# RMS-norm sum of squares: from a GpSimd fold of square tiles to four accumulating TensorE groups at every norm

A Trainium2 kernel in raw Bass, reviewed for correctness before it was run.

## The reference

~~~python
import jax, jax.numpy as jnp
from jax import lax
import numpy as np
import math
D_MODEL = 2048
BATCH = 1
SEQ = 256
DEPTH = 2
CHUNK = 64
QBLOCK = 128
N_A_LAYERS = DEPTH // 2
N_B_LAYERS = DEPTH - N_A_LAYERS
EXPAND = 2
W_A = EXPAND * D_MODEL
POOL_WINDOWS = (2, 4, 8, 16)
N_POOL_GROUPS = len(POOL_WINDOWS)
G_A = W_A // N_POOL_GROUPS
N_HEADS = 16
QK_NOPE = 128
QK_ROPE = 64
QK_HEAD = QK_NOPE + QK_ROPE
V_HEAD = 128
KV_LORA = 512
Q_LORA = 512
W_B = N_HEADS * V_HEAD
ROPE_THETA = 10000.0
EPS = 1e-6
def rmsnorm(x, g):
    x32 = x.astype(jnp.float32)
    r = x32 * lax.rsqrt(jnp.mean(x32 * x32, axis=-1, keepdims=True) + EPS)
    return (r * g.astype(jnp.float32)).astype(x.dtype)
def rope_tables(positions):
    inv = ROPE_THETA ** (-jnp.arange(0, QK_ROPE, 2, dtype=jnp.float32) / QK_ROPE)
    ang = positions.astype(jnp.float32)[..., None] * inv
    return jnp.cos(ang), jnp.sin(ang)
def apply_rope(t, cos, sin):
    c = cos[:, :, None, :].astype(t.dtype)
    s = sin[:, :, None, :].astype(t.dtype)
    t1, t2 = t[..., : QK_ROPE // 2], t[..., QK_ROPE // 2:]
    return jnp.concatenate([t1 * c - t2 * s, t2 * c + t1 * s], axis=-1)
def qk_norm_rope(t, g, cos, sin):
    t = rmsnorm(t, g)
    return jnp.concatenate([t[..., :QK_NOPE], apply_rope(t[..., QK_NOPE:], cos, sin)], axis=-1)
def causal_mean_pool(u, w):
    B, S, C = u.shape
    u32 = u.astype(jnp.float32)
    c0 = jnp.concatenate([jnp.zeros((B, 1, C), jnp.float32), jnp.cumsum(u32, axis=1)], axis=1)
    padded = jnp.pad(c0, ((0, 0), (w - 1, 0), (0, 0)))
    window_sum = c0[:, 1:] - padded[:, :S]
    count = jnp.minimum(jnp.arange(1, S + 1, dtype=jnp.float32), float(w))
    return (window_sum / count[None, :, None]).astype(u.dtype)
def pool_mixer_layer(x, norm_g, w_in, w_group, scale, w_out):
    B, S, _ = x.shape
    h = rmsnorm(x, norm_g)
    proj = h @ w_in
    u, gate = proj[..., :W_A], proj[..., W_A:]
    u = u.reshape(B, S, N_POOL_GROUPS, G_A)
    pooled = jnp.stack(
        [causal_mean_pool(u[:, :, gi], w) - u[:, :, gi] for gi, w in enumerate(POOL_WINDOWS)],
        axis=2)
    y = jnp.einsum('bsgc,gcd->bsgd', pooled, w_group).reshape(B, S, W_A) * scale
    y = y * jax.nn.silu(gate)
    return x + y @ w_out
def shared_kv(x, kv_norm_g, kv_w_a, kv_latent_g, kv_w_b, k_norm_g, cos, sin):
    B, S, _ = x.shape
    h = rmsnorm(x, kv_norm_g)
    ckv = h @ kv_w_a
    c, k_rope = ckv[..., :KV_LORA], ckv[..., KV_LORA:]
    c = rmsnorm(c, kv_latent_g)
    kv = (c @ kv_w_b).reshape(B, S, N_HEADS, QK_NOPE + V_HEAD)
    k_nope, v = kv[..., :QK_NOPE], kv[..., QK_NOPE:]
    k_rope = jnp.broadcast_to(k_rope[:, :, None, :], (B, S, N_HEADS, QK_ROPE))
    k = qk_norm_rope(jnp.concatenate([k_nope, k_rope], axis=-1), k_norm_g, cos, sin)
    return k, v
def chunk_causal_attention(q, k, v):
    S = q.shape[1]
    scale = QK_HEAD ** -0.5
    outs = []
    for i in range(S // QBLOCK):
        q0, k_end = i * QBLOCK, (i + 1) * QBLOCK
        s = jnp.einsum('bqhd,bkhd->bhqk', q[:, q0:k_end], k[:, :k_end],
                       preferred_element_type=jnp.float32) * scale
        q_chunk = (q0 + jnp.arange(QBLOCK)) // CHUNK
        k_chunk = jnp.arange(k_end) // CHUNK
        mask = k_chunk[None, :] <= q_chunk[:, None]
        s = jnp.where(mask[None, None], s, -1e30)
        p = jax.nn.softmax(s, axis=-1).astype(v.dtype)
        outs.append(jnp.einsum('bhqk,bkhd->bqhd', p, v[:, :k_end]))
    return jnp.concatenate(outs, axis=1)
def mla_layer(x, k, v, norm_g, w_in, q_latent_g, w_q_b, q_norm_g, w_out, cos, sin):
    B, S, _ = x.shape
    h = rmsnorm(x, norm_g)
    proj = h @ w_in
    q_lat, gate = proj[..., :Q_LORA], proj[..., Q_LORA:]
    q = (rmsnorm(q_lat, q_latent_g) @ w_q_b).reshape(B, S, N_HEADS, QK_HEAD)
    q = qk_norm_rope(q, q_norm_g, cos, sin)
    o = chunk_causal_attention(q, k, v).reshape(B, S, W_B)
    return x + (o * jax.nn.silu(gate)) @ w_out
def first_inputs(seed: int = 0) -> dict:
    key = jax.random.key(seed)
    ks = jax.random.split(key, 24)
    f32 = jnp.float32
    def w(k, shape, fan_in):
        return jax.random.normal(k, shape, f32) * (fan_in ** -0.5)
    def gain(k, shape):
        return 1.0 + 0.02 * jax.random.normal(k, shape, f32)
    x = jax.random.normal(ks[0], (BATCH, SEQ, D_MODEL), f32)
    offsets = jax.random.randint(ks[1], (BATCH,), 0, 64, dtype=jnp.int32) * CHUNK
    positions = (offsets[:, None] + jnp.arange(SEQ, dtype=jnp.int32)[None, :]).astype(jnp.int32)
    return {
        "x": x,
        "positions": positions,
        "a_norm_g": gain(ks[2], (N_A_LAYERS, D_MODEL)),
        "a_w_in": w(ks[3], (N_A_LAYERS, D_MODEL, 2 * W_A), D_MODEL),
        "a_w_group": w(ks[4], (N_A_LAYERS, N_POOL_GROUPS, G_A, G_A), G_A),
        "a_scale": gain(ks[5], (N_A_LAYERS, W_A)),
        "a_w_out": w(ks[6], (N_A_LAYERS, W_A, D_MODEL), W_A),
        "kv_norm_g": gain(ks[7], (D_MODEL,)),
        "kv_w_a": w(ks[8], (D_MODEL, KV_LORA + QK_ROPE), D_MODEL),
        "kv_latent_g": gain(ks[9], (KV_LORA,)),
        "kv_w_b": w(ks[10], (KV_LORA, N_HEADS * (QK_NOPE + V_HEAD)), KV_LORA),
        "k_norm_g": gain(ks[11], (QK_HEAD,)),
        "b_norm_g": gain(ks[12], (N_B_LAYERS, D_MODEL)),
        "b_w_in": w(ks[13], (N_B_LAYERS, D_MODEL, Q_LORA + W_B), D_MODEL),
        "b_q_latent_g": gain(ks[14], (N_B_LAYERS, Q_LORA)),
        "b_w_q_b": w(ks[15], (N_B_LAYERS, Q_LORA, N_HEADS * QK_HEAD), Q_LORA),
        "b_q_norm_g": gain(ks[16], (N_B_LAYERS, QK_HEAD)),
        "b_w_out": w(ks[17], (N_B_LAYERS, W_B, D_MODEL), W_B),
    }
def first_block(x, positions, a_norm_g, a_w_in, a_w_group, a_scale, a_w_out,
              kv_norm_g, kv_w_a, kv_latent_g, kv_w_b, k_norm_g,
              b_norm_g, b_w_in, b_q_latent_g, b_w_q_b, b_q_norm_g, b_w_out):
    cos, sin = rope_tables(positions)
    k = v = None
    for layer in range(DEPTH):
        if layer < N_A_LAYERS:
            x = pool_mixer_layer(x, a_norm_g[layer], a_w_in[layer], a_w_group[layer],
                                 a_scale[layer], a_w_out[layer])
        else:
            if layer == N_A_LAYERS:
                k, v = shared_kv(x, kv_norm_g, kv_w_a, kv_latent_g, kv_w_b, k_norm_g, cos, sin)
            j = layer - N_A_LAYERS
            x = mla_layer(x, k, v, b_norm_g[j], b_w_in[j], b_q_latent_g[j], b_w_q_b[j],
                          b_q_norm_g[j], b_w_out[j], cos, sin)
    return x
DEPTH_2 = 1
HEAD_DIM = 64
A_HEADS = 16
A_KV_HEADS = 2
WINDOW = 128
BLOCK = 128
B_HEADS = 16
KV_RANK = 256
IDX_HEADS = 16
IDX_DIM = 64
TOPK_MAX = 256
NUM_BUCKETS = 32
MAX_DISTANCE = 128
D_FF = 5632
CONV_WIDTH = 3
NEG_INF = -1e30
IDX_SCALE = IDX_DIM ** -0.5 * IDX_HEADS ** -0.5
MIX_WIDTH = (A_HEADS + B_HEADS) * HEAD_DIM
A_Q = A_HEADS * HEAD_DIM
A_KV = A_KV_HEADS * HEAD_DIM
B_Q = B_HEADS * HEAD_DIM
I_Q = IDX_HEADS * IDX_DIM
IN_WIDTH = A_Q + 2 * A_KV + B_Q + KV_RANK + I_Q + IDX_DIM + IDX_HEADS
SPLIT_POINTS = (
    A_Q,
    A_Q + A_KV,
    A_Q + 2 * A_KV,
    A_Q + 2 * A_KV + B_Q,
    A_Q + 2 * A_KV + B_Q + KV_RANK,
    A_Q + 2 * A_KV + B_Q + KV_RANK + I_Q,
    A_Q + 2 * A_KV + B_Q + KV_RANK + I_Q + IDX_DIM,
)
def rms_norm(x, g):
    xf = x.astype(jnp.float32)
    y = xf * lax.rsqrt(jnp.mean(xf * xf, axis=-1, keepdims=True) + EPS)
    return (y * g.astype(jnp.float32)).astype(x.dtype)
def rel_bucket(dist):
    n = jnp.maximum(dist, 0)
    max_exact = NUM_BUCKETS // 2
    nf = jnp.maximum(n, 1).astype(jnp.float32)
    large = max_exact + (jnp.log(nf / max_exact) / math.log(MAX_DISTANCE / max_exact)
                         * (NUM_BUCKETS - max_exact)).astype(jnp.int32)
    large = jnp.minimum(large, NUM_BUCKETS - 1)
    return jnp.where(n < max_exact, n, large)
def swa_attention(q, k, v, sinks, rel_table):
    Bsz, T, H, D = q.shape
    nblk = T // BLOCK
    G = H // A_KV_HEADS
    qb = q.reshape(Bsz, nblk, BLOCK, A_KV_HEADS, G, D)
    pad = ((0, 0), (BLOCK, 0), (0, 0), (0, 0))
    kp = jnp.pad(k, pad).reshape(Bsz, nblk + 1, BLOCK, A_KV_HEADS, D)
    vp = jnp.pad(v, pad).reshape(Bsz, nblk + 1, BLOCK, A_KV_HEADS, D)
    kb = jnp.concatenate([kp[:, :-1], kp[:, 1:]], axis=2)
    vb = jnp.concatenate([vp[:, :-1], vp[:, 1:]], axis=2)
    s = jnp.einsum('bnqkgd,bnskd->bnkgqs', qb, kb).astype(jnp.float32) * (D ** -0.5)
    i = jnp.arange(BLOCK, dtype=jnp.int32)[:, None]
    j = jnp.arange(2 * BLOCK, dtype=jnp.int32)[None, :]
    dist = i + BLOCK - j
    in_window = (dist >= 0) & (dist < WINDOW)
    key_pos = jnp.arange(nblk, dtype=jnp.int32)[:, None, None] * BLOCK - BLOCK + j[None]
    valid = in_window[None] & (key_pos >= 0)
    bias = jnp.transpose(rel_table[rel_bucket(dist)], (2, 0, 1))
    bias = bias.reshape(A_KV_HEADS, G, BLOCK, 2 * BLOCK).astype(jnp.float32)
    s = jnp.where(valid[None, :, None, None], s + bias[None, None], NEG_INF)
    sink = sinks.astype(jnp.float32).reshape(A_KV_HEADS, G)[None, None, :, :, None, None]
    m = jnp.maximum(jnp.max(s, axis=-1, keepdims=True), sink)
    e = jnp.exp(s - m)
    p = e / (jnp.sum(e, axis=-1, keepdims=True) + jnp.exp(sink - m))
    o = jnp.einsum('bnkgqs,bnskd->bnqkgd', p.astype(v.dtype), vb)
    return o.reshape(Bsz, T, H * D)
def dsa_attention(q, c_kv, w_uk, w_uv, q_idx, k_idx, w_idx, rel_table):
    Bsz, T, H, D = q.shape
    nblk = T // BLOCK
    topk = min(TOPK_MAX, T // 4)
    scale = D ** -0.5
    key_pos = jnp.arange(T, dtype=jnp.int32)
    def one_block(blk):
        start = blk * BLOCK
        qpos = start + jnp.arange(BLOCK, dtype=jnp.int32)
        qi = lax.dynamic_slice_in_dim(q_idx, start, BLOCK, axis=1)
        wi = lax.dynamic_slice_in_dim(w_idx, start, BLOCK, axis=1)
        qb = lax.dynamic_slice_in_dim(q, start, BLOCK, axis=1)
        dots = jnp.einsum('bqhd,bsd->bqhs', qi, k_idx).astype(jnp.float32)
        index_score = jnp.einsum('bqh,bqhs->bqs', wi.astype(jnp.float32),
                                 jax.nn.relu(dots)) * IDX_SCALE
        causal = key_pos[None, :] <= qpos[:, None]
        index_score = jnp.where(causal[None], index_score, NEG_INF)
        _, sel = lax.top_k(index_score, topk)
        c_sel = jax.vmap(lambda ck, ix: ck[ix])(c_kv, sel)
        q_lat = jnp.einsum('bqhd,hrd->bqhr', qb, w_uk)
        s = jnp.einsum('bqhr,bqkr->bqhk', q_lat, c_sel).astype(jnp.float32) * scale
        dist = qpos[None, :, None] - sel
        bias = jnp.moveaxis(rel_table[rel_bucket(dist)], -1, 2).astype(jnp.float32)
        s = jnp.where((dist >= 0)[:, :, None, :], s + bias, NEG_INF)
        p = jax.nn.softmax(s, axis=-1).astype(c_sel.dtype)
        o_lat = jnp.einsum('bqhk,bqkr->bqhr', p, c_sel)
        o = jnp.einsum('bqhr,hrd->bqhd', o_lat, w_uv)
        return o.reshape(Bsz, BLOCK, H * D)
    out = lax.map(one_block, jnp.arange(nblk, dtype=jnp.int32))
    return jnp.transpose(out, (1, 0, 2, 3)).reshape(Bsz, T, H * D)
def conv_ffn(h, w_up, conv_w, conv_b, w_down):
    u, g = jnp.split(h @ w_up, 2, axis=-1)
    u = lax.conv_general_dilated(
        u, conv_w[:, None, :], window_strides=(1,), padding=((CONV_WIDTH - 1, 0),),
        dimension_numbers=('NWC', 'WIO', 'NWC'), feature_group_count=D_FF) + conv_b
    return (jax.nn.silu(u) * g) @ w_down
def second_inputs(seed: int = 0) -> dict:
    key = jax.random.key(seed)
    ks = jax.random.split(key, 20)
    f32 = jnp.float32
    nrm = lambda k, shape, s: jax.random.normal(k, shape, f32) * s
    return {
        "x": nrm(ks[0], (BATCH, SEQ, D_MODEL), 1.0),
        "c": nrm(ks[1], (BATCH, D_MODEL), 1.0),
        "w_mod": nrm(ks[2], (DEPTH_2, D_MODEL, 6 * D_MODEL), D_MODEL ** -0.5),
        "b_mod": nrm(ks[3], (DEPTH_2, 6 * D_MODEL), 0.02),
        "norm_attn": 1.0 + nrm(ks[4], (DEPTH_2, D_MODEL), 0.02),
        "w_in": nrm(ks[5], (DEPTH_2, D_MODEL, IN_WIDTH), D_MODEL ** -0.5),
        "attn_sinks": nrm(ks[6], (DEPTH_2, A_HEADS), 0.5),
        "kv_norm": 1.0 + nrm(ks[7], (DEPTH_2, KV_RANK), 0.02),
        "w_uk": nrm(ks[8], (DEPTH_2, B_HEADS, KV_RANK, HEAD_DIM), KV_RANK ** -0.5),
        "w_uv": nrm(ks[9], (DEPTH_2, B_HEADS, KV_RANK, HEAD_DIM), KV_RANK ** -0.5),
        "rel_bias": nrm(ks[10], (NUM_BUCKETS, A_HEADS + B_HEADS), 0.3),
        "w_out": nrm(ks[11], (DEPTH_2, MIX_WIDTH, D_MODEL), MIX_WIDTH ** -0.5),
        "norm_ffn": 1.0 + nrm(ks[12], (DEPTH_2, D_MODEL), 0.02),
        "w_up": nrm(ks[13], (DEPTH_2, D_MODEL, 2 * D_FF), D_MODEL ** -0.5),
        "conv_w": nrm(ks[14], (DEPTH_2, CONV_WIDTH, D_FF), CONV_WIDTH ** -0.5),
        "conv_b": nrm(ks[15], (DEPTH_2, D_FF), 0.02),
        "w_down": nrm(ks[16], (DEPTH_2, D_FF, D_MODEL), D_FF ** -0.5),
        "norm_final": 1.0 + nrm(ks[17], (D_MODEL,), 0.02),
    }
def second_block(x, c, w_mod, b_mod, norm_attn, w_in, attn_sinks, kv_norm, w_uk, w_uv,
              rel_bias, w_out, norm_ffn, w_up, conv_w, conv_b, w_down, norm_final):
    Bsz, T, _ = x.shape
    rel_a = rel_bias[:, :A_HEADS]
    rel_b = rel_bias[:, A_HEADS:]
    c_act = jax.nn.silu(c)
    for l in range(DEPTH_2):
        mod = c_act @ w_mod[l] + b_mod[l]
        sh1, sc1, g1, sh2, sc2, g2 = [m[:, None, :] for m in jnp.split(mod, 6, axis=-1)]
        h = rms_norm(x, norm_attn[l]) * (1.0 + sc1) + sh1
        qa, ka, va, qb, ckv, qi, ki, wi = jnp.split(h @ w_in[l], SPLIT_POINTS, axis=-1)
        qa = qa.reshape(Bsz, T, A_HEADS, HEAD_DIM)
        ka = ka.reshape(Bsz, T, A_KV_HEADS, HEAD_DIM)
        va = va.reshape(Bsz, T, A_KV_HEADS, HEAD_DIM)
        qb = qb.reshape(Bsz, T, B_HEADS, HEAD_DIM)
        ckv = rms_norm(ckv, kv_norm[l])
        qi = qi.reshape(Bsz, T, IDX_HEADS, IDX_DIM)
        out_a = swa_attention(qa, ka, va, attn_sinks[l], rel_a)
        out_b = dsa_attention(qb, ckv, w_uk[l], w_uv[l], qi, ki, wi, rel_b)
        mix = jnp.concatenate([out_a, out_b], axis=-1) @ w_out[l]
        x = x + g1 * mix
        h = rms_norm(x, norm_ffn[l]) * (1.0 + sc2) + sh2
        x = x + g2 * conv_ffn(h, w_up[l], conv_w[l], conv_b[l], w_down[l])
    return rms_norm(x, norm_final)
def setup_inputs(seed=0):
    out = dict(first_inputs(seed))
    for name, value in second_inputs(seed + 1).items():
        if name != "x":
            out[name + "_2"] = value
    return out
def reference(
    x, positions, a_norm_g, a_w_in, a_w_group, a_scale, a_w_out, kv_norm_g, kv_w_a, kv_latent_g,
    kv_w_b, k_norm_g, b_norm_g, b_w_in, b_q_latent_g, b_w_q_b, b_q_norm_g, b_w_out, c_2,
    w_mod_2, b_mod_2, norm_attn_2, w_in_2, attn_sinks_2, kv_norm_2, w_uk_2, w_uv_2, rel_bias_2,
    w_out_2, norm_ffn_2, w_up_2, conv_w_2, conv_b_2, w_down_2, norm_final_2,
):
    x = first_block(
        x, positions, a_norm_g, a_w_in, a_w_group, a_scale, a_w_out, kv_norm_g, kv_w_a,
        kv_latent_g, kv_w_b, k_norm_g, b_norm_g, b_w_in, b_q_latent_g, b_w_q_b, b_q_norm_g,
        b_w_out,
    )
    return second_block(
        x, c_2, w_mod_2, b_mod_2, norm_attn_2, w_in_2, attn_sinks_2, kv_norm_2, w_uk_2, w_uv_2,
        rel_bias_2, w_out_2, norm_ffn_2, w_up_2, conv_w_2, conv_b_2, w_down_2, norm_final_2,
    )
_drawn_inputs = setup_inputs
def setup_inputs(seed=0):
    import zlib
    import numpy as np
    out = dict(_drawn_inputs(seed))
    spreads = {}
    factors = {'a_norm_g': 3.294,
     'a_scale': 4.562,
     'kv_norm_g': 8.0,
     'kv_latent_g': 8.0,
     'k_norm_g': 8.0,
     'b_norm_g': 8.0,
     'b_q_latent_g': 8.0,
     'b_q_norm_g': 8.0,
     'norm_attn_2': 17.196,
     'attn_sinks_2': 64.0,
     'kv_norm_2': 64.0,
     'norm_ffn_2': 33.792,
     'conv_b_2': 62.104,
     'norm_final_2': 7.812,
     'b_mod_2': 3.54,
     'rel_bias_2': 8.0}
    for name, (base, spread) in spreads.items():
        noise = np.random.default_rng([zlib.crc32(name.encode()), seed]).standard_normal(out[name].shape)
        drawn = base * np.exp(spread * noise) if base else spread * noise
        out[name] = __import__('jax').numpy.asarray(drawn.astype(out[name].dtype))
    for name, factor in factors.items():
        out[name] = (out[name] * factor).astype(out[name].dtype)
    return out
~~~

## The kernel before

This version passed the check below.

Parts that the change does not touch are left out, as marked.

~~~python
from contextlib import ExitStack, contextmanager
import numpy as np
import concourse.bass as bass
from concourse import mybir
F32 = mybir.dt.float32
F32R = mybir.dt.float32r
I32 = mybir.dt.int32
ALU = mybir.AluOpType
ACT = mybir.ActivationFunctionType
AX = mybir.AxisListType
P = 128
TOK = 256
HALVES = TOK // P
D = 2048
KD = D // P
EPS = 1e-6
NEG = -1e30
POOL_WINDOWS = (2, 4, 8, 16)
GROUPS = len(POOL_WINDOWS)
W_A = 2 * D
G_A = W_A // GROUPS
PAD = max(POOL_WINDOWS)
HEADS = 16
NOPE, ROPE, VD, LORA = 128, 64, 128, 512
QK = NOPE + ROPE
CHUNK = 64
PAIRS = HEADS // 2
HD = 64
TILES = HEADS * HD // P
RANK = 256
TOPK = 64
WINDOW = 128
BUCKETS = 32
DFF = 5632
KF = DFF // P
FBLOCKS = DFF // 512
IDX_SCALE = HD ** -0.5 * HEADS ** -0.5
COL_QA, COL_KA, COL_VA, COL_QB, COL_C, COL_QI, COL_KW = 0, 1024, 1152, 1280, 2304, 2560, 3584
KW = HD + HEADS
T_KA, T_VA, T_QB, T_C, T_QI = COL_KA // P, COL_VA // P, COL_QB // P, COL_C // P, COL_QI // P
PROJ = COL_KW // P
N_VEC = 29
RING = 4
AHEAD = 3
SLAB_K = 2
SLAB_N = 512
SLAB = SLAB_K * SLAB_N
SC = P + TOK
V_A_NORM, V_A_SCALE, V_KV_NORM, V_KV_LAT, V_B_NORM, V_Q_LAT = 0, 16, 48, 64, 68, 84
V_NORM_ATTN, V_C, V_KV_NORM2, V_KN, V_QN, V_KR, V_QR, V_KRS, V_QRS = 88, 104, 120, 122, 123, 124, 125, 126, 127
V_BMOD, V_NORM_FFN, V_NORM_FIN, V_CONV, V_CONVB = 128, 224, 240, 256, 256 + 3 * KF
V_ROWS = V_CONVB + KF
TWO_PI_A = 6.28125
TWO_PI_B = float(np.float32(np.round((2 * np.pi - TWO_PI_A) * 2 ** 21) / 2 ** 21))
TWO_PI_C = float(2 * np.pi - TWO_PI_A - TWO_PI_B)
ROUND = 1.5 * 2 ** 23
PI_CLAMP = 3.1415925
def constants():
# ... lines 59 to 70 left out
    parts["rcount"] = np.tile(np.concatenate([1 / np.minimum(t + 1, w) for w in POOL_WINDOWS])[None], (P, 1))
    parts["rwindow"] = np.tile(np.array([1 / w for w in POOL_WINDOWS])[None], (P, 1))
    parts["inv_freq"] = np.tile(np.float32(10000.0) ** (-np.arange(0, ROPE, 2, dtype=np.float32) / np.float32(ROPE)), 4)[:, None]
# ... lines 74 to 117 left out
def two_block_kernel(nc, t, out, cols):
    fixed = ExitStack()
    with fixed:
        def sb(name, shape, dt=F32, scope=fixed):
            return scope.enter_context(nc.sbuf_tensor(name, shape, dt))
        def sem(name):
            return fixed.enter_context(nc.semaphore(name))
# ... lines 125 to 149 left out
        acc = [fixed.enter_context(nc.psum_tensor(f"acc{s}", [P, 4, TOK], F32)) for s in range(2)]
        sums = fixed.enter_context(nc.psum_tensor("sums", [P, 2, 512], F32))
        side = fixed.enter_context(nc.psum_tensor("side", [P, 2, 512], F32))
        rms_sum, lat_sum = sums[:, 0, 0:TOK], sums[:, 1, 0:TOK]
        acc_banks = [a[:, :, :].rearrange("p (b j) t -> p b (j t)", b=2) for a in acc]
        bias_lines = nc.dram_tensor("bias_lines", [2 * HEADS, P, SC], F32)
# ... lines 156 to 226 left out
        with ExitStack() as scope:
            conv = sb("conv", [P, 4, TOK], F32, scope)
            conv_silu = sb("conv_silu", [P, 4, TOK], F32, scope)
            f_raw = sb("f_raw", [P, 4, TOK], F32, scope)
            f_hi = [sb(f"f_hi{s}", [P, 4, TOK], F32R, scope) for s in range(2)]
            f_lo = [sb(f"f_lo{s}", [P, 4, TOK], F32R, scope) for s in range(2)]
            y_tok = [sb(f"y_tok{s}", [P, HALVES, 512], F32, scope) for s in range(2)]
        raw_landed = [sem(f"raw_landed{s}") for s in range(RING)]
        hi_ready = sem("hi_ready")
        lo_ready = sem("lo_ready")
        slab_used = sem("slab_used")
        acc_taken = [sem(f"acc_taken{s}") for s in range(2)]
        ident_in, table_in, vec_in, x_in, rel_in, pos_in, bias_in, bias_out, sinks_in = map(sem, (
            "ident_in", "table_in", "vec_in", "x_in", "rel_in", "pos_in", "bias_in", "bias_out", "sinks_in"))
        const_set, x_turned, vec_turned, vec_ready, line_sum, line_ready = map(sem, (
            "const_set", "x_turned", "vec_turned", "vec_ready", "line_sum", "line_ready"))
        x_ready = sem("x_ready")
        sq_ready, sq_folded, sq_summed, std_ready, norm_ready, h_hi_ready, h_lo_ready = map(sem, (
            "sq_ready", "sq_folded", "sq_summed", "std_ready", "norm_ready", "h_hi_ready", "h_lo_ready"))
        pool_ready, pool_hi_ready, pool_lo_ready = map(sem, ("pool_ready", "pool_hi_ready", "pool_lo_ready"))
        y_hi_ready, y_lo_ready = map(sem, ("y_hi_ready", "y_lo_ready"))
        csilu_ready, mod_summed, mod_ready = map(sem, ("csilu_ready", "mod_summed", "mod_ready"))
        mod_landed = [sem(f"mod_landed{s}") for s in range(2)]
        lat_sq, lat_stat, lat_std, lat_norm, lat_hi_ready, lat_lo_ready = map(sem, (
            "lat_sq", "lat_stat", "lat_std", "lat_norm", "lat_hi_ready", "lat_lo_ready"))
        angle_ready, trig_ready, kr_ready, kr_done = map(sem, ("angle_ready", "trig_ready", "kr_ready", "kr_done"))
        m_ksq, m_sq, m_swapped, m_folded, gate_ready, m_stat, m_std, m_recip, m_diag_ready, m_spread, m_kinv_ready, m_qk, m_score, m_max_ready, m_exp, m_prob_ready, \
            m_turned, m_turned_in, m_pv, m_out_ready, m_mix_hi, mix_lo = map(sem, (
                "m_ksq", "m_sq", "m_swapped", "m_folded", "gate_ready", "m_stat", "m_std", "m_recip", "m_diag_ready", "m_spread", "m_kinv_ready", "m_qk", "m_score", "m_max_ready",
                "m_exp", "m_prob_ready", "m_turned", "m_turned_in", "m_pv", "m_out_ready", "m_mix_hi", "mix_lo"))
        side_done, side_taken, bias_ready = map(sem, ("side_done", "side_taken", "bias_ready"))
        idx_dots, idx_relu, idx_added = map(sem, ("idx_dots", "idx_relu", "idx_added"))
        att = []
        for kind in ("win", "sel"):
            att.append({n: sem(f"{kind}_{n}") for n in (
                "score", "max", "exp", "inv", "prob", "turned", "turned_in", "pv", "mix_hi", "mix_lo")})
        conv_silu_ready, f_hi_ready, f_lo_ready = map(sem, ("conv_silu_ready", "f_hi_ready", "f_lo_ready"))
        fin_ready, fin_turned = sem("fin_ready"), sem("fin_turned")
        y_stored = [sem(f"y_stored{s}") for s in range(2)]
        y_copied = sem("y_copied")
        dve_step = sem("dve_step")
        mod_started = sem("mod_started")
        mod_step = sem("mod_step")
        def query_parts(tile, split):
            w = tile[:, 0:SLAB_K * 2 * QK].rearrange("p (k n) -> p k n", k=SLAB_K)
# ... lines 272 to 281 left out
        def _(sp):
            slabs = Count()
            def load(src, k, n):
                sp.wait_ge(lo_ready, slabs.value(1))
                s = slabs.slot(RING)
                sp.dma_start(raw[s][:, 0:k * n].rearrange("p (k n) -> p k n", k=k),
                             src.rearrange("(k p) n -> p k n", p=P)).then_inc(raw_landed[s], 16)
# ... lines 289 to 374 left out
        def _(gp):
            gp.wait_ge(csilu_ready, 1)
            w_mod = t["w_mod_2"][0]
            slabs, steps = Count(), Count()
            def mod_load(v, j):
                s = j % 2
                gp.dma_start(mod_raw[s][:, :], w_mod[(j // 2) * P:(j // 2 + 1) * P, bass.ds(v * D + (j % 2) * 1024, 1024)])\
                    .then_inc(mod_landed[s], 16)
            with loop(gp, 6, [(slabs, 2 * KD), (steps, 4 * KD - 2)]) as v:
                mod_load(v, 0)
                mod_load(v, 1)
                gp.wait_ge(mod_ready, v + 1)
                for j in range(2 * KD):
                    s, k = j % 2, j // 2
                    a = mod_acc[:, s * 1024:(s + 1) * 1024]
                    gp.wait_ge(mod_landed[s], slabs.turn(2, 1) * 16)
                    gp.sem_inc(mod_started, 1)
                    slabs.step()
                    if k == 0:
                        gp.tensor_scalar(a, mod_raw[s][:, :], silu_c[:, 0:1], 1.0, ALU.mult, ALU.mult).then_inc(mod_step, 1)
                        steps.step()
                    else:
                        gp.tensor_scalar(mod_raw[s][:, :], mod_raw[s][:, :], silu_c[:, k:k + 1], 1.0, ALU.mult, ALU.mult)\
                            .then_inc(mod_step, 1)
                        steps.step()
                        gp.wait_ge(mod_step, steps.value())
                        gp.tensor_tensor(a, a, mod_raw[s][:, :], ALU.add).then_inc(mod_step, 1)
                        steps.step()
                    gp.wait_ge(mod_step, steps.value())
                    if j + 2 < 2 * KD:
                        mod_load(v, j + 2)
            def fold(n):
                for m in range(2):
                    gp.wait_ge(sq_ready, 4 * n + 2 + m)
                    gp.tensor_tensor(tmp[0][:, :, :], tmp[0][:, :, :], tmp[1][:, :, :], ALU.add).then_inc(sq_folded, 1)
                    gp.wait_ge(sq_folded, 2 * (n - 2) + m + 1)
            fold(2)
            def bias_mask(kind, n):
                gp.wait_ge(bias_in, 16 * (n + 1))
                gp.tensor_tensor(bias[:, :, :], bias[:, :, :],
                                 tab(kind).unsqueeze(1).broadcast_to([P, HEADS, TOK]), ALU.add).then_inc(bias_ready, 1)
            def scale(kind):
                for p in range(TILES):
                    gp.wait_ge(att[kind]["inv"], p + 1)
                    pr, inv = prob[p % AHEAD], a_inv[p % AHEAD]
                    for half, (lo, hi) in enumerate(((0, P), (P, SC))):
                        for e in range(2):
                            last = gp.tensor_scalar(pr[:, e, lo:hi], pr[:, e, lo:hi], inv[:, half, e:e + 1], 1.0, ALU.mult, ALU.mult)
                    last.then_inc(att[kind]["prob"], 1)
            bias_mask("window_mask", 0)
            scale(0)
            bias_mask("causal_mask", 1)
            scale(1)
            fold(3)
            fold(4)
        @block.scalar
        def _(act):
            slabs, done, macros, groups, lats = (Count() for _ in range(5))
            def split(n):
                for _ in range(n):
                    s = slabs.slot(RING)
                    act.wait_ge(raw_landed[s], slabs.turn(RING, 1) * 16)
                    act.wait_ge(slab_used, slabs.value(1))
                    act.activation(w_hi[s][:, :], raw[s][:, :], ACT.Copy).then_inc(hi_ready, 1)
                    slabs.step()
            def split_queries(n):
                for _ in range(n):
                    s = slabs.slot(RING)
                    act.wait_ge(raw_landed[s], slabs.turn(RING, 1) * 16)
                    act.wait_ge(slab_used, slabs.value(1))
                    for o, x in zip(query_parts(w_hi[s], True), query_parts(raw[s], False)):
                        last = act.activation(o, x, ACT.Copy)
                    last.then_inc(hi_ready, 1)
                    slabs.step()
            def product(n):
                done.step(n)
                act.wait_ge(slab_used, done.value(RING))
                s = macros.slot(2)
                return s
# ... lines 454 to 459 left out
                (0, V_NORM_ATTN, 16, t["norm_attn_2"][0]), (0, V_C, 16, t["c_2"][0]), (0, V_KV_NORM2, 2, t["kv_norm_2"][0]),
                (0, V_KN, 1, t["k_norm_g"][0:NOPE]), (0, V_QN, 1, t["b_q_norm_g"][0, 0:NOPE]),
                (1, 0, 96, t["b_mod_2"][0]), (1, 96, 16, t["norm_ffn_2"][0]), (1, 112, 16, t["norm_final_2"])]
            for r, at, n, v in vec_src:
                act.dma_start(rows[r][at:at + n, :], v.rearrange("(r c) -> r c", c=P)).then_inc(vec_in, 16)
            act.dma_start(rel[:, :], t["rel_bias_2"][:, :]).then_inc(rel_in, 16)
            act.dma_start(pos[:, :], t["positions"][0:1, :].broadcast_to([P, TOK])).then_inc(pos_in, 16)
            def square(m, buffers=tmp):
                if m >= 2:
                    act.wait_ge(sq_summed, groups.value(-1))
                act.activation(buffers[m % 2][:, :, :], xT[:, 4 * m:4 * m + 4, :], ACT.Square).then_inc(sq_ready, 1)
                groups.step()
            def tiles_final(m):
                by = macros.total() - 4 + m
                act.wait_ge(acc_taken[by % 2], by // 2 + 2)
            sums_done, folds = Count(), Count()
            def root(n):
                sums_done.step(n)
                act.wait_ge(sq_summed, sums_done.value())
                act.activation(rms_std[:, :], rms_sum, ACT.Sqrt, bias=eps[:, :], scale=1.0 / D).then_inc(std_ready, 1)
            def squares():
                for m in range(4):
                    tiles_final(m)
                    if m >= 2:
                        folds.step()
                        act.wait_ge(sq_folded, folds.value())
                    act.activation(tmp[min(m, 1)][:, :, :], xT[:, 4 * m:4 * m + 4, :], ACT.Square).then_inc(sq_ready, 1)
                    groups.step()
                root(2)
            norms = Count()
            def h_split(shift=None, hi=h_hi):
                for j in range(KD // 2):
                    norms.step()
                    act.wait_ge(norm_ready, norms.value())
                    x = tmp[j // 2 % 2][:, j % 2 * 2:j % 2 * 2 + 2, :]
                    if shift is None:
                        last = act.activation(hi[:, 2 * j:2 * j + 2, :], x, ACT.Copy)
                    else:
                        for n in range(2):
                            c = 2 * j + n
                            last = act.activation(hi[:, c, :], x[:, n, :], ACT.Identity, bias=mod[:, shift, c:c + 1])
                    last.then_inc(h_hi_ready, 1)
            for m in range(4):
                act.wait_ge(x_ready, m + 1)
                square(m)
            split(RING)
            root(4)
            act.wait_ge(vec_ready, 1)
            act.activation(silu_c[:, :], vec[:, V_C:V_C + KD], ACT.Silu).then_inc(csilu_ready, 1)
            h_split()
            pools = Count()
            with loop(act, GROUPS, [(slabs, 56), (done, 56), (macros, 10), (pools, 2)]) as g:
                def pooled_hi(q):
                    pools.step()
                    act.wait_ge(pool_ready, pools.value())
                    act.activation(pool_hi[:, 4 * q:4 * q + 4, :], tmp[q][:, :, :], ACT.Copy).then_inc(pool_hi_ready, 1)
                def y_split(q):
                    act.wait_ge(acc_taken[macros.slot(2)], macros.turn(2, 2))
                    macros.step()
                    act.activation(y_hi[:, 4 * q:4 * q + 4, :], tmp[q][:, :, :], ACT.Copy).then_inc(y_hi_ready, 1)
                done.step(16)
                macros.step(2)
# ... lines 522 to 526 left out
                for q in range(2):
                    s = product(8)
                    taken(act.activation(gate_a[:, 4 * q:4 * q + 4, :], acc[s][:, :, :], ACT.Silu))
                    split(8 if q == 0 else 4)
                split(2)
                y_split(0)
# ... lines 533 to 540 left out
            def latent(a, b):
                after_taken()
                act.activation(b[:, :, :], a[:, :, :], ACT.Square).then_inc(lat_sq, 1)
                lats.step()
            def latent_split(a, hi, k):
# ... lines 546 to 548 left out
                act.activation(hi[:, :, :], a[:, 0:k, :], ACT.Copy).then_inc(lat_hi_ready, 1)
            def swap_halves(o, x):
                for n in range(2):
                    to, x0 = n * ROPE, x[n]
                    act.activation(o[to:to + 32, :], x0[32:64, :], ACT.Copy)
                    last = act.activation(o[to + 32:to + 64, :], x0[0:32, :], ACT.Copy)
                return last
            h_split(hi=hk_hi)
            split(4)
            for m in range(2):
                square(m, kq)
            h_split()
            split(4)
            for m in range(2, 4):
                square(m, kq)
            root(4)
            split(1)
            done.step(8 + 1 + 8)
            latent(kq[0], kq[1])
            after_taken()
            act.activation(kr_sq[:, :], kr_raw[0:ROPE, :], ACT.Square)
            act.activation(kr_raw[ROPE:P, :], kr_raw[0:ROPE, :], ACT.Copy)
            swap_halves(kr_swap, (kr_raw, kr_raw)).then_inc(kr_ready, 1)
            split(2)
            latent_split(kq[0], c_hi, 4)
            split(6)
            act.wait_ge(lat_lo_ready, 1)
            latent(kq[0], kq[1])
            for m in range(4):
                split(8 if m < 3 else 6)
                if m == 3:
                    split_queries(2)
                done.step(8)
                after_taken()
                act.activation(gate_b[:, 4 * m:4 * m + 4, :], tmp[m % 2][:, :, :], ACT.Silu).then_inc(gate_ready, 1)
                if m == 1:
                    act.wait_ge(angle_ready, 1)
# ... lines 586 to 592 left out
            bias_store(0)
            pairs = Count()
            def m_stage_k(slot):
                s = product(2)
                macros.step()
                act.wait_ge(m_pv, pairs.value(1))
                act.activation(vs[slot][:, :, :], acc[s][:, 2:4, :], ACT.Copy)
                act.activation(tmp[0][:, 0:2, :], acc[s][:, 0:2, :], ACT.Square).then_inc(m_ksq, 1)
            def m_stage_q():
                s = product(2)
                macros.step()
                act.activation(tmp[0][:, 2:4, :], acc[s][:, 0:2, :], ACT.Square)
                act.activation(qr_sq[:, :], acc[s][:, 2, :], ACT.Square).then_inc(m_sq, 1)
                return s
            def m_swap(s):
# ... lines 608 to 684 left out
            with loop(act, 3, [(slabs, 16), (done, 16), (macros, 2)]) as i:
                for m in range(2):
                    split(8)
                    s = product(8)
                    taken(act.activation(proj[:, bass.ds(i * 8 + m * 4, 4), :], acc[s][:, :, :], ACT.Copy))
            act.activation(tmp[0][:, 0:2, :], proj[:, T_C:T_C + 2, :], ACT.Square).then_inc(lat_sq, 1)
            lats.step()
            bias_store(3)
# ... lines 693 to 731 left out
            for o in ([kb[:, 4 * n:4 * n + 4, :] for n in range(2)], [vb_tok[:, n, :] for n in range(2)]):
                done.step(2)
                act.wait_ge(slab_used, done.value(RING))
                for n in range(2):
                    s = macros.slot(2)
# ... lines 737 to 778 left out
        def _(dve):
# ... lines 780 to 803 left out
            def product(n):
                done.step(n)
                dve.wait_ge(slab_used, done.value(RING))
                return macros.slot(2)
            def taken(ins):
# ... lines 809 to 814 left out
            for m in range(4):
                dve.wait_ge(x_turned, m + 1)
                dve.tensor_copy(xT[:, 4 * m:4 * m + 4, :], acc[m % 2][:, :, :]).then_inc(x_ready, 1)
            split(RING)
            def norm_root():
                norms.step()
                dve.wait_ge(std_ready, norms.value())
                link(dve.reciprocal(rms_inv[:, :], rms_std[:, :]))
            def norm(gain, shift=None, inv=True, hi=h_hi, lo=h_lo):
                first = h_lows.total()
                def part(j):
                    return tmp[j // 2 % 2][:, j % 2 * 2:j % 2 * 2 + 2, :]
                def scaled(j):
                    if j >= 4:
                        dve.wait_ge(h_lo_ready, first + j - 3)
                    for n in range(2):
                        c = 2 * j + n
                        if inv:
                            last = dve.scalar_tensor_tensor(part(j)[:, n, :], xT[:, c, :], gain(c), rms_inv[:, :], ALU.mult, ALU.mult)
                        else:
                            last = dve.tensor_scalar(part(j)[:, n, :], xT[:, c, :], gain(c), None, ALU.mult)
                    last.then_inc(norm_ready, 1)
                def low(j):
                    h_lows.step()
                    dve.wait_ge(h_hi_ready, h_lows.value())
                    c = 2 * j
                    if shift is None:
                        last = dve.tensor_tensor(lo[:, c:c + 2, :], part(j), f32(hi[:, c:c + 2, :]), ALU.subtract)
                    else:
                        for n in range(2):
                            last = dve.scalar_tensor_tensor(lo[:, c + n, :], part(j)[:, n, :], mod[:, shift, c + n:c + n + 1],
                                                            f32(hi[:, c + n, :]), ALU.add, ALU.subtract)
                    last.then_inc(h_lo_ready, 1)
                scaled(0)
                scaled(1)
# ... lines 850 to 876 left out
            with loop(dve, GROUPS, [(slabs, 56), (done, 56), (macros, 10), (pools, 2), (ys, 2), (steps, 6), (mods, 1)]) as g:
                window = (g * g * g + g * 5) // 3 + 2
                def pool(q):
# ... lines 880 to 892 left out
                    macros.step()
                    dve.tensor_copy(tmp[q][:, :, 0:PAD], first16[:, :, :]).then_inc(pool_ready, 1)
                def pooled_lo(q):
                    pools.step()
                    dve.wait_ge(pool_hi_ready, pools.value())
                    c = slice(4 * q, 4 * q + 4)
                    dve.tensor_tensor(pool_lo[:, c, :], tmp[q][:, :, :], f32(pool_hi[:, c, :]), ALU.subtract).then_inc(pool_lo_ready, 1)
                def gate(q):
                    s = product(4)
# ... lines 902 to 905 left out
                def y_low(q):
                    ys.step()
                    dve.wait_ge(y_hi_ready, ys.value())
                    c = slice(4 * q, 4 * q + 4)
                    dve.tensor_tensor(y_lo[:, c, :], tmp[q][:, :, :], f32(y_hi[:, c, :]), ALU.subtract).then_inc(y_lo_ready, 1)
                split(8)
                pool(0)
# ... lines 913 to 1250 left out
        def _(pe):
            slabs, macros, groups, h_groups, lats = (Count() for _ in range(5))
            pe.sem_inc(slab_used, RING)
            pe.sem_inc(m_pv, 2)
            ident = tab("ident")
            def mm(o, lhsT, rhs, start=False, stop=False):
                return pe.matmul(o, lhsT, rhs, start=start, stop=stop, skip_group_check=True)
            def w_slot(k, n):
                s = slabs.slot(RING)
                hi = w_hi[s][:, 0:k * n].rearrange("p (k n) -> p k n", k=k)
                lo = w_lo[s][:, 0:k * n].rearrange("p (k n) -> p k n", k=k)
                pe.wait_ge(lo_ready, slabs.value(RING + 1))
                return hi, lo
            def set_free():
# ... lines 1265 to 1268 left out
            def gemm(n_slabs, x_hi, x_lo, tiles, k=SLAB_K, n=SLAB_N, before=None, x0=0):
                a = acc[set_free()]
                for s in range(n_slabs):
# ... lines 1272 to 1274 left out
                    for i, (c0, rows) in enumerate(tiles):
                        o = a[0:rows, i, :]
                        for kk in range(k):
                            x = s * k + kk + x0
                            first = s == 0 and kk == 0 and i % 2 == 0
                            end = s == n_slabs - 1 and kk == k - 1 and (i % 2 == 1 or i == len(tiles) - 1)
                            mm(o, hi[:, kk, c0:c0 + rows], x_hi[:, x, :], start=first)
                            mm(o, hi[:, kk, c0:c0 + rows], x_lo[:, x, :])
                            last = mm(o, lo[:, kk, c0:c0 + rows], x_hi[:, x, :], stop=end)
                    last.then_inc(slab_used, 1)
                    slabs.step()
            four = [(i * P, P) for i in range(4)]
            def sum_squares(k_tiles, o, x, first, end):
                for n in range(k_tiles):
                    last = mm(o, ones[:, 0:P], x[:, n, :], start=first and n == 0, stop=end and n == k_tiles - 1)
                return last
            def norm_sums(buffers=tmp):
                for m in range(4):
                    groups.step()
                    pe.wait_ge(sq_ready, groups.value())
                    sum_squares(4, rms_sum, buffers[m % 2], m == 0, m == 3).then_inc(sq_summed, 1)
            folds = Count()
            def folded_sums():
                folds.step(2)
                groups.step(4)
                pe.wait_ge(sq_folded, folds.value())
                sum_squares(4, rms_sum, tmp[0], True, False).then_inc(sq_summed, 1)
                pe.wait_ge(sq_ready, groups.value())
                sum_squares(4, rms_sum, tmp[1], False, True).then_inc(sq_summed, 1)
            def h_ready(base):
                def before(s):
                    pe.wait_ge(h_lo_ready, base + s + 1)
                return before
            pe.wait_ge(ident_in, 16)
            pe.wait_ge(x_in, 16)
            for m in range(4):
                if m >= 2:
                    pe.wait_ge(x_ready, m - 1)
                for n in range(4):
                    for half in range(HALVES):
                        c = (4 * m + n) * P
                        last = pe.transpose(acc[m % 2][:, n, half * P:(half + 1) * P], x_tok[:, half, c:c + P], ident)
                last.then_inc(x_turned, 1)
            pe.wait_ge(const_set, 1)
            norm_sums()
            pe.wait_ge(vec_in, 16 * N_VEC)
            for r, n in enumerate((P, P, P, V_ROWS - 3 * P)):
                last = pe.transpose(side[:, 0, r * P:r * P + n], rows[r][0:n, :], ident[0:n, 0:n])
            last.then_inc(vec_turned, 1)
            mods = Count()
            def mod_sum():
                mods.step()
# ... lines 1327 to 1329 left out
                last.then_inc(mod_summed, 1)
            pools, ys = Count(), Count()
            with loop(pe, GROUPS, [(slabs, 56), (macros, 10), (pools, 2), (ys, 2), (mods, 1)]) as g:
                for m in range(4):
# ... lines 1334 to 1347 left out
            gemm(8, hk_hi, hk_lo, four, before=h_ready(8))
            norm_sums(kq)
            gemm(1, hk_hi, hk_lo, [(0, ROPE)], k=KD, n=ROPE)
            def latent_sum(x, k):
                lats.step()
                pe.wait_ge(lat_sq, lats.value())
                sum_squares(k, lat_sum, x, True, True).then_inc(lat_stat, 1)
            def query_latent(s):
                h_ready(16)(s)
# ... lines 1357 to 1361 left out
            pe.wait_ge(mod_ready, 5)
            mm(side[0:2 * HEADS, 1, 0:SC], rel[:, :], tab("onehot", rows=BUCKETS), start=True, stop=True).then_inc(line_sum, 1)
            with loop(pe, 2, [(slabs, 16), (macros, 2)]) as i:
                for m in range(2):
# ... lines 1366 to 1398 left out
            def m_queries(before=None):
                gemm(2, q_hi, q_lo, four[0:3], n=2 * QK, before=before)
            def m_sums(first=False):
                pairs.step()
                pe.wait_ge(m_folded, pairs.value())
# ... lines 1404 to 1443 left out
            def m_spreads(s):
                if s == 0:
                    return
                pe.wait_ge(m_diag_ready, pairs.value())
                mm(sums[:, 1, :], ones[:, 0:P], m_diag[:, :], start=True, stop=True).then_inc(m_spread, 1)
                heads.step()
            m_keys()
            pe.wait_ge(lat_lo_ready, 2)
            m_queries()
            m_keys(lambda: m_sums(first=True))
            m_scores(0)
            m_queries(m_spreads)
# ... lines 1456 to 1466 left out
            m_scores(1)
            m_output(0)
            m_spreads(1)
            def last_pair(s):
                if s == 0:
                    pe.wait_ge(mix_lo, PAIRS - 1)
                if s == 4:
                    m_turn()
                if s == 5:
                    m_output(1)
                if s == 7:
                    pe.wait_ge(mix_lo, PAIRS)
            gemm(8, h_hi, h_lo, four, before=last_pair)
            for m in range(1, 4):
                gemm(8, h_hi, h_lo, four)
            folded_sums()
            mod_sum()
            with loop(pe, 3, [(slabs, 16), (macros, 2)]) as i:
                for m in range(2):
                    gemm(8, h_hi, h_lo, four, before=h_ready(24))
            gemm(8, h_hi, h_lo, four, before=lambda s: s == 2 and latent_sum(tmp[0], 2))
            by = macros.total() - 2
            pe.wait_ge(acc_taken[by % 2], by // 2 + 2)
            pe.wait_ge(mod_ready, 7)
            for n in range(2):
                mm(side[:, 0, n * TOK:(n + 1) * TOK], tab(f"dup{n}"), proj[:, T_KA, :], start=n == 0, stop=n == 1)
            for half in range(HALVES):
                tok = slice(half * P, (half + 1) * P)
                last = pe.transpose(side[:, 1, tok], proj[:, T_VA, tok], ident)
            last.then_inc(side_done, 1)
            gemm(2, h_hi, h_lo, [(0, KW)], k=8, n=KW)
            pe.wait_ge(acc_taken[(macros.total() - 1) % 2], (macros.total() - 1) // 2 + 2)
            pe.wait_ge(side_taken, 1)
            mm(side[:, 1, 0:TOK], tab("dup0", rows=HD), kiwi[0:HD, :], start=True, stop=True)
            pe.wait_ge(std_ready, 3)
            for half in range(HALVES):
                tok = slice(half * P, (half + 1) * P)
# ... lines 1504 to 1508 left out
            def tile_scores(o, q, k):
                for e in range(2):
                    d = slice(e * HD, (e + 1) * HD)
                    mm(o[:, e, 0:P], q[d, 0:P], k[d, 0:P], start=True)
                    last = mm(o[:, e, P:SC], q[d, P:TOK], k[d, :], stop=True)
                return last
            def attention(kind):
                sm = att[kind]
                def scores(p):
                    if p >= 2:
                        pe.wait_ge(sm["max"], p - 1)
                    q, k = (proj[:, p, :], ka_dup[:, p // 4, :]) if kind == 0 else (proj[:, T_QB + p, :], kb[:, p, :])
                    tile_scores(acc_banks[p % 2], q, k).then_inc(sm["score"], 1)
                def turned(p):
# ... lines 1523 to 1572 left out
                        mm(o, lat_hi[:, r, tok], lo[:, 0, c])
                        last = mm(o, lat_lo[:, r, tok], hi[:, 0, c], stop=r == 1)
                last.then_inc(slab_used, 1)
                slabs.step()
            pe.wait_ge(att[0]["mix_lo"], TILES)
            with loop(pe, 2, [(slabs, 8), (macros, 2)]) as i:
                for m in range(2):
                    gemm(4, h_hi, h_lo, four)
            for s in range(2):
                pe.wait_ge(acc_taken[s], (macros.total() + 1 - s) // 2 + 1)
            attention(1)
            pe.wait_ge(att[1]["mix_lo"], TILES)
            with loop(pe, 2, [(slabs, 8), (macros, 2)]) as i:
                for m in range(2):
                    gemm(4, h_hi, h_lo, four, x0=TILES)
            folded_sums()
            ffs = Count()
            def ff_up(before=None):
                for m in range(2):
                    gemm(8, h_hi, h_lo, four, before=before)
            def ff_down(a):
                ffs.step()
                pe.wait_ge(f_lo_ready, ffs.value())
                for m in range(4):
                    gemm(2, f_hi[a], f_lo[a], four)
            ff_up(h_ready(32))
            with loop(pe, FBLOCKS // 2, [(slabs, 48), (macros, 12), (ffs, 2)]) as i:
                for a in range(2):
                    ff_up()
                    ff_down(a)
            ff_down(0)
            folded_sums()
            for s in range(2):
                pe.wait_ge(acc_taken[s], (macros.total() + 1 - s) // 2 + 1)
            for m in range(4):
                pe.wait_ge(fin_ready, m + 1)
                if m >= 2:
                    pe.wait_ge(y_copied, m - 1)
                for half in range(HALVES):
                    for n in range(4):
                        last = pe.transpose(acc_banks[m % 2][:, half, n * P:(n + 1) * P], tmp[m % 2][:, n, half * P:(half + 1) * P], ident)
                last.then_inc(fin_turned, 1)
INPUTS = ("x", "positions", "a_norm_g", "a_w_in", "a_w_group", "a_scale", "a_w_out", "kv_norm_g", "kv_w_a", "kv_latent_g",
          "kv_w_b", "k_norm_g", "b_norm_g", "b_w_in", "b_q_latent_g", "b_w_q_b", "b_q_norm_g", "b_w_out", "c_2",
          "w_mod_2", "b_mod_2", "norm_attn_2", "w_in_2", "attn_sinks_2", "kv_norm_2", "w_uk_2", "w_uv_2", "rel_bias_2",
          "w_out_2", "norm_ffn_2", "w_up_2", "conv_w_2", "conv_b_2", "w_down_2", "norm_final_2")
def kernel(**inputs):
    import concourse.bacc as bacc
    from concourse.bass_utils import run_bass_kernel_spmd
    nc = bacc.Bacc("TRN2", target_bir_lowering=False, num_devices=1)
    consts, cols = constants()
    arrays = {name: np.ascontiguousarray(inputs[name]) for name in INPUTS}
    arrays["consts"] = consts
    dram = {name: nc.dram_tensor(f"in_{name}", a.shape, mybir.dt.from_np(a.dtype), kind="ExternalInput").ap()
            for name, a in arrays.items()}
    out = nc.dram_tensor("out_0", (1, TOK, D), F32, kind="ExternalOutput").ap()
# ... lines 1629 to 1632 left out
~~~

## The change

Every RMS norm now computes its sum of squares in one way. ScalarE squares four groups of `xT` into `tmp[0]` and `tmp[1]` alternately (`kq[0]` and `kq[1]` at the `kq` norm), and TensorE accumulates each group into `rms_sum` through `norm_sums()`. The GpSimd `fold` calls, the `sq_folded` semaphore and the separate `sums_done` and `folds` counters go away, so `sq_summed` advances by four at every norm and `root()` can wait on `groups`. GpSimd is then free to go from the modulation loop straight to the bias masks, and ScalarE no longer waits for it inside a norm.

~~~diff
--- before.py
+++ after.py
@@ -240,10 +240,10 @@
             "ident_in", "table_in", "vec_in", "x_in", "rel_in", "pos_in", "bias_in", "bias_out", "sinks_in"))
         const_set, x_turned, vec_turned, vec_ready, line_sum, line_ready = map(sem, (
             "const_set", "x_turned", "vec_turned", "vec_ready", "line_sum", "line_ready"))
         x_ready = sem("x_ready")
-        sq_ready, sq_folded, sq_summed, std_ready, norm_ready, h_hi_ready, h_lo_ready = map(sem, (
-            "sq_ready", "sq_folded", "sq_summed", "std_ready", "norm_ready", "h_hi_ready", "h_lo_ready"))
+        sq_ready, sq_summed, std_ready, norm_ready, h_hi_ready, h_lo_ready = map(sem, (
+            "sq_ready", "sq_summed", "std_ready", "norm_ready", "h_hi_ready", "h_lo_ready"))
         pool_ready, pool_hi_ready, pool_lo_ready = map(sem, ("pool_ready", "pool_hi_ready", "pool_lo_ready"))
         y_hi_ready, y_lo_ready = map(sem, ("y_hi_ready", "y_lo_ready"))
         csilu_ready, mod_summed, mod_ready = map(sem, ("csilu_ready", "mod_summed", "mod_ready"))
         mod_landed = [sem(f"mod_landed{s}") for s in range(2)]
@@ -402,14 +402,8 @@
                         steps.step()
                     gp.wait_ge(mod_step, steps.value())
                     if j + 2 < 2 * KD:
                         mod_load(v, j + 2)
-            def fold(n):
-                for m in range(2):
-                    gp.wait_ge(sq_ready, 4 * n + 2 + m)
-                    gp.tensor_tensor(tmp[0][:, :, :], tmp[0][:, :, :], tmp[1][:, :, :], ALU.add).then_inc(sq_folded, 1)
-                    gp.wait_ge(sq_folded, 2 * (n - 2) + m + 1)
-            fold(2)
             def bias_mask(kind, n):
                 gp.wait_ge(bias_in, 16 * (n + 1))
                 gp.tensor_tensor(bias[:, :, :], bias[:, :, :],
                                  tab(kind).unsqueeze(1).broadcast_to([P, HEADS, TOK]), ALU.add).then_inc(bias_ready, 1)
@@ -424,10 +418,8 @@
             bias_mask("window_mask", 0)
             scale(0)
             bias_mask("causal_mask", 1)
             scale(1)
-            fold(3)
-            fold(4)
         @block.scalar
         def _(act):
             slabs, done, macros, groups, lats = (Count() for _ in range(5))
             def split(n):
@@ -471,22 +463,21 @@
                 groups.step()
             def tiles_final(m):
                 by = macros.total() - 4 + m
                 act.wait_ge(acc_taken[by % 2], by // 2 + 2)
-            sums_done, folds = Count(), Count()
-            def root(n):
-                sums_done.step(n)
-                act.wait_ge(sq_summed, sums_done.value())
+            def root():
+                act.wait_ge(sq_summed, groups.value())
                 act.activation(rms_std[:, :], rms_sum, ACT.Sqrt, bias=eps[:, :], scale=1.0 / D).then_inc(std_ready, 1)
-            def squares():
+            def squares(first=False):
                 for m in range(4):
-                    tiles_final(m)
-                    if m >= 2:
-                        folds.step()
-                        act.wait_ge(sq_folded, folds.value())
-                    act.activation(tmp[min(m, 1)][:, :, :], xT[:, 4 * m:4 * m + 4, :], ACT.Square).then_inc(sq_ready, 1)
-                    groups.step()
-                root(2)
+                    if first:
+                        act.wait_ge(x_ready, m + 1)
+                    else:
+                        tiles_final(m)
+                    square(m)
+                if first:
+                    split(RING)
+                root()
             norms = Count()
             def h_split(shift=None, hi=h_hi):
                 for j in range(KD // 2):
                     norms.step()
@@ -498,13 +489,9 @@
                         for n in range(2):
                             c = 2 * j + n
                             last = act.activation(hi[:, c, :], x[:, n, :], ACT.Identity, bias=mod[:, shift, c:c + 1])
                     last.then_inc(h_hi_ready, 1)
-            for m in range(4):
-                act.wait_ge(x_ready, m + 1)
-                square(m)
-            split(RING)
-            root(4)
+            squares(first=True)
             act.wait_ge(vec_ready, 1)
             act.activation(silu_c[:, :], vec[:, V_C:V_C + KD], ACT.Silu).then_inc(csilu_ready, 1)
             h_split()
             pools = Count()
@@ -560,9 +547,9 @@
             h_split()
             split(4)
             for m in range(2, 4):
                 square(m, kq)
-            root(4)
+            root()
             split(1)
             done.step(8 + 1 + 8)
             latent(kq[0], kq[1])
             after_taken()
@@ -1292,16 +1279,8 @@
                 for m in range(4):
                     groups.step()
                     pe.wait_ge(sq_ready, groups.value())
                     sum_squares(4, rms_sum, buffers[m % 2], m == 0, m == 3).then_inc(sq_summed, 1)
-            folds = Count()
-            def folded_sums():
-                folds.step(2)
-                groups.step(4)
-                pe.wait_ge(sq_folded, folds.value())
-                sum_squares(4, rms_sum, tmp[0], True, False).then_inc(sq_summed, 1)
-                pe.wait_ge(sq_ready, groups.value())
-                sum_squares(4, rms_sum, tmp[1], False, True).then_inc(sq_summed, 1)
             def h_ready(base):
                 def before(s):
                     pe.wait_ge(h_lo_ready, base + s + 1)
                 return before
@@ -1478,9 +1457,9 @@
                     pe.wait_ge(mix_lo, PAIRS)
             gemm(8, h_hi, h_lo, four, before=last_pair)
             for m in range(1, 4):
                 gemm(8, h_hi, h_lo, four)
-            folded_sums()
+            norm_sums()
             mod_sum()
             with loop(pe, 3, [(slabs, 16), (macros, 2)]) as i:
                 for m in range(2):
                     gemm(8, h_hi, h_lo, four, before=h_ready(24))
@@ -1584,9 +1563,9 @@
             pe.wait_ge(att[1]["mix_lo"], TILES)
             with loop(pe, 2, [(slabs, 8), (macros, 2)]) as i:
                 for m in range(2):
                     gemm(4, h_hi, h_lo, four, x0=TILES)
-            folded_sums()
+            norm_sums()
             ffs = Count()
             def ff_up(before=None):
                 for m in range(2):
                     gemm(8, h_hi, h_lo, four, before=before)
@@ -1600,9 +1579,9 @@
                 for a in range(2):
                     ff_up()
                     ff_down(a)
             ff_down(0)
-            folded_sums()
+            norm_sums()
             for s in range(2):
                 pe.wait_ge(acc_taken[s], (macros.total() + 1 - s) // 2 + 1)
             for m in range(4):
                 pe.wait_ge(fin_ready, m + 1)
~~~

## The check

The check is the build for the chip, then a run in the instruction-level simulator with its race detector on. The run must end, and the outputs must be finite and agree with the reference within bounds. The ways it can end:

A. it passes
B. a data race: two accesses to the same memory (SBUF, PSUM or DRAM) that nothing orders, a PSUM bank conflict among them
C. a semaphore race: a wait that different increments can meet, or an increment or clear that is not ordered with a wait and can change what the wait sees
D. deadlock or hang: instructions wait on each other for ever, whether the build finds the cycle, the simulator stops, or the run times out
E. NaN or inf turns up in an output or on the way
F. wrong values: finite, but they differ from the reference by more than the check allows
G. a read of memory that was never written or still holds another tile's data, or an access out of bounds
H. the build refuses the kernel: no space, an operand or instruction that the hardware rules do not allow, or a check of the builder such as low-precision accumulation
I. the chip stops the program with an error

## The review, before the run

**Counts.** The removed `fold(n)` waited for `sq_ready >= 4 * n + 2 + m` with n = 2, 3, 4. This places the three later `squares()` calls at groups 8, 12 and 16, after the first norm (0–3) and the `kq` norm (4–7).

PE now calls `norm_sums` five times, each with four `groups.step()` and four `sq_summed` increments. ScalarE steps `groups` once per `square`. Both sides total 20.

In `square`, m = 2 at group 10 waits for `groups.value(-1)` = 9, and m = 3 waits for 10. `root()` then waits for 12. The next norms give 13, 14, 16 and 17, 18, 20. Group g-2 used the same buffer, and `sq_summed >= g-1` says its sum is done. The `kq` root waits for 8, as before.

**tmp reuse.** Square 2 overwrites `tmp[0]`, which PE reads for group 0. The guard is `act.wait_ge(sq_summed, groups.value(-1))`, and the increment sits on the last matmul of that group. Square 3 and `tmp[1]` are the same.

Squares 0 and 1 write the same buffers at the same points as before, after `tiles_final`. VectorE writes `tmp` again in `norm` only after `std_ready`, which follows all four sums.

**Deadlock.** ScalarE at m = 2 now needs PE, where it used to need GpSimd. PE reaches `norm_sums()` after the four output gemms.

No `split` lies inside `squares()` on the non-first path. The old `tiles_final(3)` already needed the fourth macro finished and taken, so every slab those gemms need is split before `squares()` starts. PE can finish the gemms, see `sq_ready` 9 and 10, and release squares 2 and 3. VectorE waits for ScalarE's root only after it has taken the tiles. No cycle is visible.

**rms_sum bank.** PE may write `sums[:, 0]` sooner than under the fold, once square 0 is done. That square follows `tiles_final(0)`, so earlier ScalarE and VectorE reads of the bank precede it. In the first case PE has also passed `pe.wait_ge(mix_lo, PAIRS)`.

The previous `root` read precedes the next `sq_ready` in ScalarE order. The later use of `std_ready` at 3 still means the third root.

`start` is set only at m = 0, n = 0. One clear per bank is what the Trainium skill's page "PSUM — Partial Sum Buffer" asks for in an accumulation group. No other PE instruction comes between the four groups.

**GpSimd without the fold: the least trusted place.** `bias_mask("window_mask", 0)` can run earlier, and GpSimd loses an ordering edge from ScalarE. It still waits for `bias_in` 16, and that DMA's own destination must already be free of earlier users. Readers wait for `bias_ready`.

The mask table was loaded at the start. The bias lines are computed by PE from `tab("onehot", rows=BUCKETS)` in the same tables and are downstream of that load, so `bias_in` should carry the order. The bias DMA issue code is not shown.

The sixth `mod_sum()` used to follow `sq_folded`, which implied that the GpSimd modulation loop had ended. Its own wait is in omitted lines. The same function serves the loop over `GROUPS`, where no fold helped it, so its wait must already be sufficient.

**Names and structure.** Both visible `root(4)` calls became `squares(first=True)` and `root()`. The first call keeps the order: four waits on `x_ready`, `split(RING)`, root. A stale `sq_folded` in omitted code would fail at build, but nothing shown suggests one.

**Numerics.** The squares are summed by the same matmul with `ones` that the first norm used. The sum is regrouped only, with no new dtype. All of `tmp` that PE reads is written by a full `[P, 4, TOK]` square.

Chances: A 0.92, B 0.03, C 0.01, D 0.02, E 0.002, F 0.008, G 0.002, H 0.006, I 0.002.

Forecast: A

## The result

The version passed the check.

## Why

The change swaps one protocol for another that was already in use. The first norm and the `kq` norm summed four groups through `norm_sums` in the version before, which passed. The other three norms now do the same, so what matters is that both engines moved together.

**Counters.** TensorE runs `norm_sums` at five places, with four `.then_inc(sq_summed, 1)` each. ScalarE's `square` steps `groups` once per group. The totals after the norms are 4, 8, 12, 16 and 20 on both sides.

So `act.wait_ge(sq_summed, groups.value())` in `root` waits for 12 at the third norm. The version before waited for 10 there, because a folded norm gave only two increments. Had one `folded_sums()` and the semaphore stayed in place without the fold, TensorE would wait for `sq_folded` for ever. Had `root` kept the old count of 10, it could pass after two of the four groups, with TensorE still writing the bank.

**Reuse of `tmp`.** In `square`, group m = 2 of the third norm finds `groups` at 10 and waits for `sq_summed` 9, which is the sum of the group that last used `tmp[0]`. Group m = 3 waits for 10, the last user of `tmp[1]`. The old `tmp[min(m, 1)]` had to go with the fold. If it had stayed, m = 2 would write `tmp[1]` when only the `tmp[0]` sum was known to be finished, and TensorE would read stale squares from `tmp[0]`.

**One accumulation over four groups.** `sum_squares(4, rms_sum, buffers[m % 2], m == 0, m == 3)` starts only on the first matmul and stops only on the last. The Trainium skill's page "PSUM — Partial Sum Buffer" says a `first_mm` clears the written bits of the whole bank in the quadrants it writes. A start on each group would therefore have kept only the last group's sum. The `sums[:, 1, :]` products fall in another bank, since 512 fp32 fill one.

**No cycle.** In TensorE's order, the gemms that finish `xT` come before `norm_sums()`. In ScalarE's order, `tiles_final(m)` comes before each square, and the non-first path of `squares` contains no `split`. The four tiles need no slab that ScalarE still has to split inside `squares`. TensorE reaches the sums and releases the squares at m = 2 and m = 3.

**GpSimd.** Its fold held the only increments of `sq_folded` in the lines shown, and the semaphore's declaration, increments and waits all went. Its next work after the modulation loop is still held by `gp.wait_ge(bias_in, 16 * (n + 1))`, and `scale` by `att[kind]["inv"]`.

**What is not settled.** The lines that issue the bias DMA, and the wait inside `mod_sum`, are left out. That they give enough order without the fold is known only from the pass with the race detector on. Whether the change saves time is not shown, and no variant with a part left out was run.

## On a chip

The simulator pass shows neither the speed nor the behaviour on a chip; a run on a chip is not run. The skill's PSUM page says that accesses by two engines to one bank and quadrant at the same time raise an error there and can return wrong data. In the code shown, ScalarE's read of `rms_sum` is ordered after TensorE's writes by `sq_summed`, and the left-out users of `sums` rest on the race detector alone.

## The review in hindsight

The forecast was right. The deciding step was counting `groups` and `sq_summed` on both engines across all five norms (4, 8, 12, 16, 20), together with the value that each reused buffer waits for (9 and 10 at the third norm). That closed the count, the early read of the bank and the overwrite of `tmp` at once.

The deadlock step was also sound. It compared what ScalarE needs from TensorE now with what `tiles_final(3)` already needed before, and it noted that no `split` lies inside the non-first path.

The place it trusted least, GpSimd starting its masks earlier, could not be closed by a visible line. The review said so and argued from `bias_in` and the table load, which the pass bears out without proving that chain. Its argument for `mod_sum`, that the same function already worked in the `GROUPS` loop without a fold, is a good one for a wait in left-out lines. One statement is wider than the code: that VectorE writes `tmp` in `norm` only after `std_ready`. At the `kq` norm ScalarE runs both `h_split` calls, which wait for `norm_ready`, before `root`, so `norm` writes `tmp` there before that norm's `std_ready`; the squares lie in `kq`, so nothing breaks. For the three changed norms the calls to `norm`, or at the last one VectorE's direct writes of `tmp`, are in left-out lines.

## What to carry to other kernels

When a stage is taken out of a producer and consumer chain, recount its semaphores on every engine over every use, because a wait that stays at the old total can hang or pass too early. Check that the buffer index and its reuse wait changed as a pair. When one sum in PSUM spans several groups, check that only the first matmul starts it. When an engine loses a wait, list what that engine does next and find the semaphore that still holds it back.
